# A change to a kernel

A Trainium2 kernel in Tile for eight cores. Each change is traced through the code before it is run; then its result is given, and at the end why.

## The inputs

From the reference program:

~~~python
D_MODEL = 2048
BATCH = 1
SEQ = 256
DEPTH = 2
CTX_LEN = 256
GRID_W = 64
MIX_WIDTH = D_MODEL
F_GROUPS = 4
F_WIDTH = MIX_WIDTH // 4
F_GDIM = F_WIDTH // F_GROUPS
POOL_WINDOWS = (2, 4, 8, 16)
P_GROUPS = len(POOL_WINDOWS)
P_WIDTH = MIX_WIDTH // 4
P_GDIM = P_WIDTH // P_GROUPS
RET_WIDTH = MIX_WIDTH // 2
RET_HEADS = 8
RET_DK = RET_WIDTH // RET_HEADS
RET_CHUNK = 128
N_BRANCH = 3
ROPE_BASE = 10000.0
EPS = 1e-6
F_X_OFF = 0
F_G_OFF = F_X_OFF + F_WIDTH
P_X_OFF = F_G_OFF + F_WIDTH
P_G_OFF = P_X_OFF + P_WIDTH
R_Q_OFF = P_G_OFF + P_WIDTH
R_K_OFF = R_Q_OFF + RET_WIDTH
R_V_OFF = R_K_OFF + RET_WIDTH
R_G_OFF = R_V_OFF + RET_WIDTH
MG_OFF = R_G_OFF + RET_WIDTH
IN_WIDTH = MG_OFF + N_BRANCH * D_MODEL
kernel_name = "hybrid_fourier_pool_retention_dit"
_drawn_inputs = setup_float32
def setup_float32(seed: int = 0) -> dict:
    key = jax.random.key(0)
    ks = jax.random.split(key, 20)
    f32 = jnp.float32
    D = D_MODEL
    def nrm(k, shape, scale):
        return jax.random.normal(k, shape, f32) * scale
    base_decay = (5.0 + jnp.arange(RET_HEADS, dtype=f32)) * math.log(2.0)
    return {
        "x": nrm(ks[0], (BATCH, SEQ, D), 1.0),
        "c": nrm(ks[1], (BATCH, D), 1.0),
        "ctx": nrm(ks[2], (BATCH, CTX_LEN, D), 1.0),
        "c_ctx": nrm(ks[3], (D,), 1.0),
        "w_ada": nrm(ks[4], (DEPTH, D, 3 * D), D ** -0.5),
        "b_ada": nrm(ks[5], (DEPTH, 3 * D), 0.01),
        "norm_g": 1.0 + nrm(ks[6], (DEPTH, D), 0.02),
        "w_in": nrm(ks[7], (DEPTH, D, IN_WIDTH), D ** -0.5),
        "w_fourier": nrm(ks[8], (DEPTH, F_GROUPS, F_GDIM, F_GDIM), F_GDIM ** -0.5),
        "w_pool": nrm(ks[9], (DEPTH, P_GROUPS, P_GDIM, P_GDIM), P_GDIM ** -0.5),
        "pool_scale": 1.0 + nrm(ks[10], (DEPTH, P_WIDTH), 0.02),
        "ret_decay_logit": base_decay[None, None, :] + nrm(ks[11], (DEPTH, 2, RET_HEADS), 0.1),
        "w_up_fourier": nrm(ks[12], (DEPTH, F_WIDTH, D), F_WIDTH ** -0.5),
        "w_up_pool": nrm(ks[13], (DEPTH, P_WIDTH, D), P_WIDTH ** -0.5),
        "w_up_ret": nrm(ks[14], (DEPTH, RET_WIDTH, D), RET_WIDTH ** -0.5),
        "w_out": nrm(ks[15], (DEPTH, D, D), D ** -0.5),
        "final_norm_g": 1.0 + nrm(ks[16], (D,), 0.02),
    }
def setup_float32(seed=0):
    import zlib
    import numpy as np
    out = dict(_drawn_inputs(seed))
    spreads = {}
    factors = {'b_ada': 3.219, 'norm_g': 2.99, 'pool_scale': 7.593, 'final_norm_g': 2.909}
    for name, (base, spread) in spreads.items():
        noise = np.random.default_rng([zlib.crc32(name.encode()), seed]).standard_normal(out[name].shape)
        drawn = base * np.exp(spread * noise) if base else spread * noise
        out[name] = __import__('jax').numpy.asarray(drawn.astype(out[name].dtype))
    for name, factor in factors.items():
        out[name] = (out[name] * factor).astype(out[name].dtype)
    return out
def setup_inputs():
    return {k: jnp.asarray(v).astype(jnp.bfloat16) for k, v in setup_float32(0).items()}
~~~

## The kernel

This version passes the check below. Parts that the changes do not touch are left out, as marked.

~~~python
import math
import ml_dtypes
import numpy as np
from concourse import mybir
import concourse.bass as bass
ALL = ("core_a", "core_b", "hbm")
BF = mybir.dt.bfloat16
F32 = mybir.dt.float32
ACT = mybir.ActivationFunctionType
OP = mybir.AluOpType
AX = mybir.AxisListType
RG = [list(range(8))]
# ... lines 13 to 15 left out
DK = 128
# ... lines 17 to 24 left out
def _constants():
# ... lines 26 to 32 left out
    flag = np.zeros((8, 128, 2), np.float32)
    for r in range(8):
        if r < 4:
            a0, a1 = np.cos(ang_n) / 16, -np.sin(ang_n) / 16
            b_mat[r, :, 0] = np.cos(ang_c) / math.sqrt(128)
            b_mat[r, :, 1] = np.sin(ang_c) / math.sqrt(128)
            flag[r, :, 0] = 1.0
        else:
# ... lines 41 to 45 left out
            flag[r, :, 1] = 1.0
        a = np.concatenate([a0, a1], axis=1)
        a_mat[r] = a.reshape(2, 128, 512).transpose(1, 0, 2)
    cols = np.stack([N - 1 - c, N - 1 - 128 - c, c, 128 + c], axis=1)
    inv = 10000.0 ** (-np.arange(32) / 32.0)
    pos = np.stack([t // 64, t % 64])
    d = np.arange(128)
    ang = pos[d // 64] * inv[d % 32][:, None]
    rot = np.zeros((128, 128))
    for x in range(128):
        if (x % 64) < 32:
            rot[x, x + 32] = -1
        else:
            rot[x, x - 32] = 1
    cf = np.concatenate([cols, np.cos(ang), np.sin(ang)], axis=1)
    cb = np.concatenate([rot.T, np.eye(128), np.ones((128, 128))], axis=1)
    return dict(
        a=a_mat.reshape(8 * 128, 1024).astype(bf),
        b=b_mat.reshape(8 * 128, 384).astype(bf),
        flag=flag.reshape(8 * 128, 2),
        cf=np.ascontiguousarray(cf, np.float32),
        cb=np.ascontiguousarray(cb).astype(bf),
    )
def kernel(tc, ins, outs):
    with (
        tc.sbuf_pool(name="cst", bufs=1) as cp,
        tc.sbuf_pool(name="wk", bufs=1) as wk,
        tc.sbuf_pool(name="wts", bufs=1) as wp,
        tc.psum_pool(name="ps", bufs=1) as pp,
        tc.manual_schedule(engines={mybir.EngineType.PE, mybir.EngineType.SP}),
    ):
        _body(tc, ins, outs, cp, wk, wp, pp)
def _body(tc, ins, outs, cp, wk, wp, pp):
    nc = tc.nc
# ... lines 80 to 88 stand in the diff
    av = [ins["w_ada"][l].rearrange("(k p) c -> p k c", p=128) for l in range(2)]
    def mmt(shape=(128, 512), dt=F32):
        return pp.tile(list(shape), dt, name="mm", tag="mm", bufs=5)
    def aux(shape, dt=F32):
        return pp.tile(list(shape), dt, name="aux", tag="aux", bufs=3)
    def w256(dt=BF, shape=(128, 16, 256), name="w256"):
        return wp.tile(list(shape), dt, name=name, tag="w256", bufs=8)
    def wkt(shape, dt, name, bufs=1):
        return wk.tile(list(shape), dt, name=name, tag=name, bufs=bufs)
    SYNC = mybir.DependencyInfo(mybir.DependencyClass.Sync, mybir.DependencyReason.DATA)
    chain = []
    def ld2(t, src, col, w):
# ... lines 101 to 157 stand in the diff
        ld2(rg, wv[l], pid * 128 + 5120, 128)
        ld2(fg, wv[l], fpo + 512, 128)
    gw, upw, outw = {}, {}, {}
    def load_gate(l, b):
        t = gw[l, b] = w256(name="wgate")
        ld2(t, wv[l], pid * 256 + 6144 + b * 2048, 256)
    def load_up(l):
        t = upw[l] = w256(name="wup")
        ld(t[:, 0:4, :], ins["w_up_fourier"][l].rearrange("(k p) c -> p k c", p=128))
        ld(t[:, 4:8, :], ins["w_up_pool"][l].rearrange("(k p) c -> p k c", p=128))
        ld(t[:, 8:16, :], ins["w_up_ret"][l].rearrange("(k p) c -> p k c", p=128))
    def load_out(l):
        t = outw[l] = w256(name="wout")
# ... lines 171 to 211 stand in the diff
        t = wkt([128, w], F32, f"nt{w}", 2)
        V.tensor_scalar(xx[:], in_, 1.0 / n, EPS, OP.mult, OP.add)
        V.tensor_scalar(out.bitcast(i32), xx[:].bitcast(i32), 1, None, OP.logical_shift_right)
        V.tensor_scalar(out.bitcast(i32), out.bitcast(i32), -1, 0x5F3759DF, OP.mult, OP.add)
        for _ in range(2):
            V.tensor_tensor(t[:], out, out, OP.mult)
            V.scalar_tensor_tensor(t[:], t[:], -0.5, xx[:], OP.mult, OP.mult)
            V.scalar_tensor_tensor(out, t[:], 1.5, out, OP.add, OP.mult)
    def row_of(cols):
        dg = wkt([128, 2, 128], F32, "dg", 2)
        rb = aux([128, 256])
        for tt in range(2):
            V.tensor_scalar(dg[:, tt], idf[:], cols[:, tt : tt + 1], None, OP.mult)
        for tt in range(2):
            PE.matmul(rb[:, tt * 128 : (tt + 1) * 128], lhsT=onef[:], rhs=dg[:, tt], start=True, stop=True)
        return rb
    def ag(dst, src, stream, pat="R p f -> S p R f"):
        with tc.collective(replica_groups=RG, shared_outs=[dst], sems=1, stream=stream) as cc:
            (recv,) = cc.sems
            inc = cc.remote_dma_broadcast_einops(dst, src, remote_sem=recv, repeat=pat)
            cc.wait_inc(recv, inc, acquire=[dst])
    idf = cp.tile([128, 128], F32, name="idf")
    onef = cp.tile([128, 128], F32, name="onef")
    V.memset(onef[:], 1.0)
    V.tensor_copy(idf[:], idb)
    colp = aux([128, 80], BF)
# ... lines 238 to 244 stand in the diff
    nlg = cp.tile([128, 4], F32, name="nlg")
    lsc = cp.tile([128, 1], F32, name="lsc")
    V.memset(lsc[:], -0.5 * math.log(DK))
    V.tensor_scalar(lx[:], lgt[:], -1.0, None, OP.mult)
    V.tensor_tensor(lx[:], lx[:], lgt[:], OP.min)
    S.activation(l1[:], lx[:], ACT.Exp)
    V.tensor_scalar(l1[:], l1[:], 1.0, None, OP.add)
    S.activation(l1[:], l1[:], ACT.Ln)
# ... lines 253 to 314 stand in the diff
            dst = hT[:, k, s * 256 : (s + 1) * 256]
            src = tps[k // 4][:, k % 4]
            shift = modg[:, k // 2, (k % 2) * 2 + s : (k % 2) * 2 + s + 1]
            if k % 2:
                S.activation(dst, src, ACT.Identity, bias=shift, scale=a0[:, k, s : s + 1])
            else:
                V.tensor_scalar(dst, src, a0[:, k, s : s + 1], shift, OP.mult, OP.add)
    mod = [cp.tile([128, 3, 2, 2], F32, name=f"mod{l}") for l in range(2)]
    col = cp.tile([128, 80], F32, name="col")
    def gemv_mm(l, j):
        ps = aux([128, 2, 2])
        for dt in range(2):
            for k in range(16):
                PE.matmul(
                    ps[:, dt, :],
                    lhsT=ada[l, j][:, k, dt * 128 : (dt + 1) * 128],
                    rhs=sc[:, :, k],
                    start=k == 0,
                    stop=k == 15,
                )
        return ps
# ... lines 336 to 353 stand in the diff
    a0v = a0[:].rearrange("p (r t) v -> p r t v", t=2)
    for v in range(2):
        V.scalar_tensor_tensor(a0v[:, :, :, v], mg[:, :, 1, :, v], 1.0, g0, OP.add, OP.mult)
    modulate(0, tps0)
    def channel_matrices():
        for l in range(2):
            ps = aux([128, 2, 128])
            PE.matmul(ps[:, 0], lhsT=cB[:, 0], rhs=wfp[:, l, 0], start=True, stop=False)
            PE.matmul(ps[:, 0], lhsT=cB[:, 2], rhs=wfp[:, l, 1], start=False, stop=True)
            PE.matmul(ps[:, 1], lhsT=cB[:, 1], rhs=wfp[:, l, 0], start=True, stop=True)
            b = cp.tile([128, 2, 128], BF, name=f"bm{l}")
            V.tensor_copy(b[:], ps[:])
            bmat.append(b)
            p = cp.tile([128, 1], F32, name=f"psc{l}")
            V.tensor_scalar(p[:], col[:, 76 + l : 77 + l], flag[:, 1:2], flag[:, 0:1], OP.mult, OP.add)
            psc.append(p)
    def own_residual():
        for s in range(2):
            tp = aux([128, 2, 256], BF)
            for dt in range(2):
                for tt in range(2):
                    PE.transpose(
                        tp[:, dt, tt * 128 : (tt + 1) * 128], xown[:, s, tt, dt * 128 : (dt + 1) * 128], idb
                    )
            t = cp.tile([128, 2, 256], BF, name=f"xTo{s}")
            V.tensor_copy(t[:], tp[:])
            xTo.append(t)
    def colmm(w, h, n):
        ps = mmt((128, n))
        for k in range(16):
            PE.matmul(ps[:], lhsT=w(k), rhs=h(k), start=k == 0, stop=k == 15)
        return ps
    def rope_a(ps):
        kb = wkt([128, 256], BF, "ropeb", 2)
        S.activation(kb[:], ps, ACT.Copy)
        t1 = wkt([128, 256], F32, "rope1", 2)
        V.tensor_tensor(t1[:], ps, cos, OP.mult)
        return kb, t1
    def rope_b(kb, t1, name):
        rp = aux([128, 256])
        PE.matmul(rp[:], lhsT=rot, rhs=kb[:], start=True, stop=True)
        t2 = wkt([128, 256], F32, "rope2", 1)
        V.tensor_tensor(t2[:], rp[:], sin, OP.mult)
        o = wkt([128, 256], BF, name, 1)
        V.tensor_tensor(o[:], t1[:], t2[:], OP.add)
        return o
    def state_mm(l, ktok, vtok):
        kd = wkt([128, 2, 2, 128], BF, "kd", 1)
        for jt in range(2):
            for d in range(2):
                V.tensor_scalar(kd[:, d, jt], ktok(jt), dcol[l][:, 2 * d + jt : 2 * d + jt + 1], None, OP.mult)
        def rest():
            sp = aux([128, 2, 128])
            for d in range(2):
                for jt in range(2):
                    PE.matmul(sp[:, d], lhsT=kd[:, d, jt], rhs=vtok(jt), start=jt == 0, stop=jt == 1)
            st = wkt([128, 2, 128], BF, "state", 1)
# ... lines 411 to 418 stand in the diff
                sp[:, jt * 256 : (jt + 1) * 256], lhsT=kT[:, jt * 128 : (jt + 1) * 128], rhs=qT[:], start=True, stop=True
            )
        pm = wkt([128, 512], BF, "pm", 1)
        V.tensor_tensor(pm[:], sp[:], dmask[l][:], OP.mult)
        if state is not None:
            qd = wkt([128, 2, 256], BF, "qd", 1)
            for d in range(2):
                V.tensor_tensor(qd[:, d], qT[:], drow[l][:, d], OP.mult)
        ua = aux([128, 512])
        for tt in range(2):
            PE.matmul(ua[:], lhsT=uv[:, tt, 0:128], rhs=cA[:, tt, :], start=tt == 0, stop=tt == 1)
        uab = wkt([128, 512], BF, "uab", 1)
        S.activation(uab[:], ua[:], ACT.Copy)
        yield
        op = aux([128, 256])
        for jt in range(2):
            PE.matmul(
                op[:],
                lhsT=uv[:, jt, 128:256],
                rhs=pm[:, jt * 256 : (jt + 1) * 256],
                start=jt == 0,
                stop=state is None and jt == 1,
            )
        if state is not None:
            for d in range(2):
                PE.matmul(op[:], lhsT=state[:, d], rhs=qd[:, d], start=False, stop=d == 1)
        sq = wkt([128, 256], BF, "sqo", 1)
        S.activation(sq[:], op[:], ACT.Square)
        zf = aux([128, 256])
        for t in range(2):
            PE.matmul(zf[:], lhsT=bmat[l][:, t], rhs=uab[:, t * 256 : (t + 1) * 256], start=t == 0, stop=t == 1)
        yield
        so = aux([128, 2])
        for tt in range(2):
# ... lines 453 to 465 stand in the diff
            for k in range(16):
                PE.matmul(ps[:], lhsT=gw[l, b][:, k, dt * 128 : (dt + 1) * 128], rhs=h(k), start=k == 0, stop=k == 15)
                if k == 7:
                    yield
            S.activation(tg[:, b, dt, :], ps[:], ACT.Tanh, scale=0.5)
            yield
    def run(gen, n=10**6):
        for _ in range(n):
            if next(gen, StopIteration) is StopIteration:
                return
    def up(l, gz, tg, gm, dts, streams):
        for g, dtg in enumerate(dts):
            m = wkt([128, len(dtg), 256], BF, f"m{len(dtg)}", 2)
            for i, dt in enumerate(dtg):
                ps = mmt((128, 2, 256))
                pr = mmt((128, 256))
                for dst, k0, k1 in ((ps[:, 0], 0, 4), (ps[:, 1], 4, 8), (pr[:], 8, 16)):
                    for k in range(k0, k1):
                        rhs = gz[:, k, 0:256] if k < 8 else gz[:, k - 8, 256:512]
                        PE.matmul(
                            dst, lhsT=upw[l][:, k, dt * 128 : (dt + 1) * 128], rhs=rhs, start=k == k0, stop=k == k1 - 1
                        )
                t0 = wkt([128, 256], BF, "mt0", 2)
                t1 = wkt([128, 256], BF, "mt1", 2)
                t2 = wkt([128, 256], BF, "mt2", 2)
                V.scalar_tensor_tensor(t0[:], tg[:, 0, dt], 1.0, ps[:, 0], OP.add, OP.mult)
                V.scalar_tensor_tensor(t1[:], tg[:, 1, dt], 1.0, ps[:, 1], OP.add, OP.mult)
                V.tensor_tensor(t0[:], t0[:], t1[:], OP.add)
                V.scalar_tensor_tensor(t2[:], tg[:, 2, dt], 1.0, pr[:], OP.add, OP.mult)
                V.tensor_tensor(m[:, i], t0[:], t2[:], OP.add)
            ag(gm[g][:], m[:].rearrange("p a b -> p (a b)"), streams[g])
            yield
    gh = [cp.tile([128, 2, 2], F32, name=f"gh{l}") for l in range(2)]
    a1 = cp.tile([128, 2, 2], F32, name="a1")
    def out0(s, gm, x1, ssg, stream):
        ps = mmt((128, 2, 256))
        sq = wkt([128, 2, 256], BF, "qd", 1)
        for dt in range(2):
            for j, k in enumerate(list(range(0, 16, 2)) + list(range(1, 16, 2))):
                PE.matmul(
                    ps[:, dt],
                    lhsT=outw[0][:, k, dt * 128 : (dt + 1) * 128],
# ... lines 508 to 511 left out
        for dt in range(2):
            V.scalar_tensor_tensor(x1[:, dt], ps[:, dt], gh[0][:, dt, s : s + 1], xTo[s][:, dt], OP.mult, OP.add)
            S.activation(sq[:, dt], x1[:, dt], ACT.Square)
        yield
        pss = aux([128, 2])
        for tt in range(2):
            for dt in range(2):
                PE.matmul(
                    pss[:, tt : tt + 1],
                    lhsT=sq[:, dt, tt * 128 : (tt + 1) * 128],
                    rhs=oneb[:, 0:1],
                    start=dt == 0,
                    stop=dt == 1,
                )
        ssp = wkt([128, 2], F32, f"ssp{s}", 1)
        V.tensor_copy(ssp[:], pss[:])
        ag(ssg[:], ssp[:], stream)
    def norm1(s, ssg, x1, gx, stream):
        rr = wkt([128, 2], F32, "rrn", 2)
        V.tensor_reduce(rr[:], ssg[:].rearrange("p r t -> p t r"), AX.X, OP.add)
        rq = wkt([128, 2], F32, "rrm", 2)
        rsqrt(rq[:], rr[:], D)
        yield
        rb = row_of(rq)
        pay = wkt([128, 2, 256], BF, f"pay{s}", 1)
        t = wkt([128, 2, 256], F32, "hn", 1)
        for dt in range(2):
            V.scalar_tensor_tensor(t[:, dt], x1[:, dt], a1[:, dt, s : s + 1], rb[:], OP.mult, OP.mult)
            V.tensor_scalar(pay[:, dt], t[:, dt], mod[1][:, 0, dt, s : s + 1], None, OP.add)
        ag(gx[:], pay[:].rearrange("p a b -> p (a b)"), stream)
    def gbuf(tag, w=512):
        return cp.tile([128, 8, w], BF, name=tag, tag=tag, bufs=1)
    gz = [gbuf("gB"), gbuf("gA")]
    gmx = gbuf("gC")
    gmc = [gbuf(f"gm1{d}", 256) for d in range(2)]
    x1 = [cp.tile([128, 2, 256], F32, name=f"x1{s}") for s in range(2)]
    tg = [cp.tile([128, 3, 2, 256], BF, name=f"tg{s}") for s in range(2)]
# ... lines 549 to 558 stand in the diff
    S.activation(kTc[:], kps[:, 0:256], ACT.Copy)
    rk = rope_a(kps[:, 256:512])
    qps = colmm(lambda k: wq[:, k, :], hj, 512)
    qTc = wkt([128, 256], BF, "qT0")
    S.activation(qTc[:], qps[:, 0:256], ACT.Copy)
    rq_ = rope_a(qps[:, 256:512])
    kTx = rope_b(*rk, "kT1")
    uv = wkt([128, 4, 256], BF, "uv")
    def uvmm(t, lhs, w, dst, eng):
        ps = mmt((128, 256))
        for k in range(16):
            PE.matmul(ps[:], lhsT=lhs(k), rhs=w(k), start=k == 0, stop=k == 15)
        if eng:
            V.tensor_copy(dst, ps[:])
        else:
            S.activation(dst, ps[:], ACT.Copy)
    for t in range(4):
        uvmm(
            t,
            lambda k: hT[:, k, t * 128 : (t + 1) * 128],
            lambda k: uvk[:, k, 0:256],
            uv[:, t],
            t % 2,
        )
        if t == 0:
            qTx = rope_b(*rq_, "qT1")
        if t == 1:
            ktp = aux([128, 2, 128], BF)
            for jt in range(2):
                PE.transpose(ktp[:, jt], kTc[:, jt * 128 : (jt + 1) * 128], idb)
            st0 = state_mm(0, lambda jt: ktp[:, jt], lambda jt: uv[:, jt, 128:256])
        if t == 2:
            channel_matrices()
    ps = colmm(lambda k: wrg[:, k, :], hj, 512)
    srg = wkt([128, 512], BF, "srg")
# ... lines 594 to 601 stand in the diff
    ORD = [(b, dt) for b in range(3) for dt in range(2)]
    gx_f = gates(0, lambda k: hT[:, k, 256:512], tg[1], ORD)
    gc_f = gates(0, lambda k: hT[:, k, 0:256], tg[0], ORD)
    next(mx)
    run(gx_f, 1)
    next(mx)
    run(gx_f, 2)
    run(mx)
    next(mc)
    run(gx_f, 1)
    next(mc)
    run(gx_f, 1)
    next(mc)
    run(gx_f, 2)
    run(mc)
    run(gx_f)
    own_residual()
    run(up(0, gz[1], tg[1], [gmx], [(0, 1)], "d"))
    run(gc_f, 2)
    gemv_out(0, 2, gemv_mm(0, 2))
    V.tensor_scalar(gh[0][:], mod[0][:, 2], 0.5, None, OP.mult)
    run(gc_f, 4)
    gemv_out(1, 1, gemv_mm(1, 1))
    gemv_out(1, 2, gemv_mm(1, 2))
    V.tensor_scalar(gh[1][:], mod[1][:, 2], 0.5, None, OP.mult)
    for dt in range(2):
        V.tensor_scalar(a1[:, dt], mod[1][:, 1, dt], 1.0, col[:, 78 + dt : 79 + dt], OP.add, OP.mult)
    ox = out0(1, lambda k: gmx[:, k // 2, (k % 2) * 256 : (k % 2) * 256 + 256], x1[1], ssg[1], "b")
    next(ox)
    run(gc_f, 1)
    run(ox)
    gemv_out(1, 0, gemv_mm(1, 0))
    run(gc_f, 3)
    gxb = gbuf("gA")
    nx = norm1(1, ssg[1], x1[1], gxb, "a")
    next(nx)
    run(gc_f, 1)
    run(nx)
    run(gc_f)
    run(up(0, gz[0], tg[0], gmc, [(0,), (1,)], "cd"))
    uvk, wq, wrg, wfg = p1w[1]
    hx = lambda k: gxb[:, k // 2, (k % 2) * 256 : (k % 2) * 256 + 256]
    kps = colmm(lambda k: uvk[:, k, 256:384], hx, 256)
    rk = rope_a(kps[:])
    qps = colmm(lambda k: wq[:, k, :], hx, 256)
    rq_ = rope_a(qps[:])
    kTx = rope_b(*rk, "kT1")
    uv = wkt([128, 4, 256], BF, "uv")
    for t in range(2):
        uvmm(t, lambda k: hx(k)[:, t * 128 : (t + 1) * 128], lambda k: uvk[:, k, 0:256], uv[:, t], 0)
        if t == 0:
            qTx = rope_b(*rq_, "qT1")
    oc = out0(0, lambda k: gmc[k % 2][:, k // 2, :], x1[0], ssg[0], "b")
    next(oc)
    ps = colmm(lambda k: wrg[:, k, :], hx, 256)
    srg = wkt([128, 512], BF, "srg")
    S.activation(srg[:, 0:256], ps[:], ACT.Silu)
    run(oc)
    ps = colmm(lambda k: wfg[:, k, :], hx, 256)
    sfg = wkt([128, 512], BF, "sfg")
    S.activation(sfg[:, 0:256], ps[:], ACT.Silu)
    ORD1 = [(b, dt) for dt in range(2) for b in range(3)]
    g1 = gates(1, hx, tg[1], ORD1)
    run(g1, 2)
    gcb = gbuf("gB")
    nx = norm1(0, ssg[0], x1[0], gcb, "c")
    next(nx)
    run(g1, 1)
    run(nx)
    run(g1, 3)
    gr = wkt([128, 256], F32, "grow")
    rb = row_of(gh[1][:, :, 1])
    V.tensor_copy(gr[:], rb[:])
    x1t = wk.tile([128, 2, 256], F32, name="x1t", tag="x1t", bufs=1)
    for tt in range(2):
        tp = aux([128, 256])
        for dt in range(2):
            PE.transpose(tp[:, dt * 128 : (dt + 1) * 128], x1[1][:, dt, tt * 128 : (tt + 1) * 128], idf[:])
        V.tensor_copy(x1t[:, tt], tp[:])
    hc = lambda k: gcb[:, k // 2, (k % 2) * 256 : (k % 2) * 256 + 256]
    for t in range(2):
        uvmm(t, lambda k: hc(k)[:, t * 128 : (t + 1) * 128], lambda k: uvk[:, k, 128:384], uv[:, 2 + t], 0)
# ... lines 684 to 691 stand in the diff
    run(g1, 1)
    next(mx)
# ... lines 694 to 727 stand in the diff
~~~

## The check

Each version is built for the chip and then run in the instruction-level simulator with its race detector on. The run must end, and the outputs must be finite and agree with the reference within bounds. A version can fail by a data race, a semaphore race, a deadlock, NaN or inf, wrong values, a read of memory that it has not written, or a refusal by the build. The simulator fills memory that was never written with NaN and refuses most reads of bytes that still belong to an earlier tile. Tile gives a tile its slot at its first write; tiles of one tag take their slots in the order in which the code first writes them, while other ready work may be reordered; a deadlock over slots is found when the kernel is built.

## Change 1, to the kernel above

~~~diff
--- before.py
+++ after.py
@@ -80,9 +80,6 @@
     V, S, PE, SP, G = nc.vector, nc.scalar, nc.tensor, nc.sync, nc.gpsimd
     K = _constants()
     cten = {n: nc.inline_tensor(a, name="cst" + n) for n, a in K.items()}
-    pid = SP.partition_id()
-    pid4 = pid % 4
-    fpo = pid * 128 + (pid // 4) * 512
     i32 = mybir.dt.int32
     x_in, ctx_in = ins["x"], ins["ctx"]
     wv = [ins["w_in"][l].rearrange("(k p) c -> p k c", p=128) for l in range(2)]
@@ -101,57 +98,55 @@
         for h in range(2):
             ks = slice(h * 8, h * 8 + 8)
             ld(t[:, ks], src[:, ks, bass.ds(col, w)])
-    def ld(out, in_, depth=2):
+    def ld(out, in_, depth=2, after=None):
         i = SP.dma_start(out=out, in_=in_)
         if len(chain) >= depth:
             tc.add_manual_dep(i.ins, chain[-depth].ins.name, SYNC, reason="bounded DMA queue")
+        if after is not None:
+            tc.add_manual_dep(i.ins, after.ins.name, SYNC, reason="the gather goes first")
         chain.append(i)
         return i
     cb = cp.tile([128, 384], BF, name="cb")
     rot, idb, oneb = cb[:, 0:128], cb[:, 128:256], cb[:, 256:384]
     stage = cp.tile([80, 128], BF, name="stage")
     raw = [w256(shape=(128, 2, 2048), name="raw") for _ in range(2)]
+    for tt in range(2):
+        ld(raw[0][:, tt, :], ctx_in[0, tt * 128 : (tt + 1) * 128, :])
+    pid = SP.partition_id()
+    pid4 = pid % 4
+    fpo = pid * 128 + (pid // 4) * 512
     lgt = cp.tile([128, 4], BF, name="lgt")
+    cf = cp.tile([128, 516], F32, name="cf")
+    ccol, cos, sin = cf[:, 0:4], cf[:, 4:260], cf[:, 260:516]
     S.dma_start(out=stage[0:16, :], in_=ins["c"][0].rearrange("(k p) -> k p", p=128))
     S.dma_start(out=stage[16:32, :], in_=ins["c_ctx"].rearrange("(k p) -> k p", p=128))
     S.dma_start(out=cb[:], in_=cten["cb"][:, :])
     S.dma_start(out=lgt[:], in_=ins["ret_decay_logit"].rearrange("l d h -> (l d h)").partition_broadcast(128))
-    S.dma_start(out=stage[32:64, :], in_=ins["norm_g"].rearrange("l (k p) -> (l k) p", p=128))
-    cf = cp.tile([128, 516], F32, name="cf")
-    ccol, cos, sin = cf[:, 0:4], cf[:, 4:260], cf[:, 260:516]
-    S.dma_start(out=cf[:, 0:4], in_=cten["cf"][:, 0:4])
-    for tt in range(2):
-        ld(raw[0][:, tt, :], ctx_in[0, tt * 128 : (tt + 1) * 128, :])
     ada = {}
-    def load_ada(l, j):
+    def load_ada(l, j, depth=2):
         t = ada[l, j] = w256(name="ada")
         for h in range(2):
-            ld(t[:, h * 8 : h * 8 + 8], av[l][:, h * 8 : h * 8 + 8, bass.ds(pid * 256 + j * 2048, 256)])
-    load_ada(0, 1)
-    load_ada(0, 0)
-    for l in range(2):
-        for j in range(3):
-            SP.dma_start(
-                out=stage[64 + l * 6 + j * 2 : 66 + l * 6 + j * 2, :],
-                in_=ins["b_ada"][l, bass.ds(pid * 256 + j * 2048, 256)].rearrange("(k p) -> k p", p=128),
-            )
-    for l in range(2):
-        SP.dma_start(
-            out=stage[76 + l : 77 + l, :],
-            in_=ins["pool_scale"][l, bass.ds(pid4 * 128, 128)].rearrange("(k p) -> k p", p=128),
-        )
+            ld(t[:, h * 8 : h * 8 + 8], av[l][:, h * 8 : h * 8 + 8, bass.ds(pid * 256 + j * 2048, 256)], depth)
+    load_ada(0, 1, 3)
+    SP.dma_start(
+        out=stage[64:76, :].rearrange("(m k) p -> m k p", k=2),
+        in_=ins["b_ada"].rearrange("l (j c) -> (l j) c", j=3)[:, bass.ds(pid * 256, 256)].rearrange(
+            "m (k p) -> m k p", p=128
+        ),
+    )
+    load_ada(0, 0, 3)
+    for tt in range(2):
+        ld(raw[1][:, tt, :], x_in[0, tt * 128 : (tt + 1) * 128, :], 3)
+    SP.dma_start(out=stage[76:78, :], in_=ins["pool_scale"][:, bass.ds(pid4 * 128, 128)])
     SP.dma_start(out=stage[78:80, :], in_=ins["norm_g"][1, bass.ds(pid * 256, 256)].rearrange("(k p) -> k p", p=128))
-    for tt in range(2):
-        ld(raw[1][:, tt, :], x_in[0, tt * 128 : (tt + 1) * 128, :])
     p1w = [None, None]
-    def load_p1(l):
+    def load_p1(l, after=None):
         uvk = wp.tile([128, 16, 384], BF, name="uvk", tag="uvk", bufs=1)
         q, rg, fg = (wp.tile([128, 16, 128], BF, name=n, tag="w128", bufs=4) for n in ("wq", "wrg", "wfg"))
         p1w[l] = uvk, q, rg, fg
         for h in range(2):
             ks = slice(h * 8, h * 8 + 8)
-            ld(uvk[:, ks, 256:384], wv[l][:, ks, bass.ds(pid * 128 + 3072, 128)])
-        yield
+            ld(uvk[:, ks, 256:384], wv[l][:, ks, bass.ds(pid * 128 + 3072, 128)], 2 if l else 4, after)
         ld2(q, wv[l], pid * 128 + 2048, 128)
         ld2(uvk[:, :, 128:256], wv[l], pid * 128 + 4096, 128)
         ld2(uvk[:, :, 0:128], wv[l], fpo, 128)
@@ -171,41 +166,6 @@
         src = ins["w_out"][l].rearrange("(k p) c -> p k c", p=128)
         for h in range(2):
             ld(t[:, h * 8 : h * 8 + 8], src[:, h * 8 : h * 8 + 8])
-    lp = load_p1(0)
-    next(lp)
-    for _ in lp:
-        pass
-    SP.dma_start(out=cf[:, 4:516], in_=cten["cf"][:, 4:516])
-    cA = cp.tile([128, 2, 512], BF, name="cA")
-    cB = cp.tile([128, 3, 128], BF, name="cB")
-    flag = cp.tile([128, 2], F32, name="flag")
-    SP.dma_start(out=cA[:].rearrange("p a b -> p (a b)"), in_=cten["a"][bass.ds(pid * 128, 128), :])
-    SP.dma_start(out=cB[:].rearrange("p a b -> p (a b)"), in_=cten["b"][bass.ds(pid * 128, 128), :])
-    SP.dma_start(out=flag[:], in_=cten["flag"][bass.ds(pid * 128, 128), :])
-    wfp = cp.tile([128, 2, 2, 128], BF, name="wfp")
-    for l in range(2):
-        for n, w in enumerate(("w_fourier", "w_pool")):
-            SP.dma_start(out=wfp[:, l, n], in_=ins[w][l, bass.ds(pid4, 1)].rearrange("a p c -> p (a c)"))
-    for b in range(3):
-        load_gate(0, b)
-    load_up(0)
-    xown = wkt([128, 2, 2, 256], BF, "x1t")
-    for s, src in enumerate((ctx_in, x_in)):
-        ld(xown[:, s], src[0, :, bass.ds(pid * 256, 256)].rearrange("(t p) c -> p t c", p=128))
-    load_ada(0, 2)
-    load_ada(1, 1)
-    load_ada(1, 2)
-    load_out(0)
-    load_ada(1, 0)
-    lp = load_p1(1)
-    for _ in lp:
-        pass
-    fgrow = cp.tile([128, 256], BF, name="fgrow")
-    SP.dma_start(out=fgrow[:], in_=ins["final_norm_g"][bass.ds(pid * 256, 256)].partition_broadcast(128))
-    for b in range(3):
-        load_gate(1, b)
-    load_up(1)
-    load_out(1)
     def rsqrt(out, in_, n):
         w = out.shape[-1]
         xx = wkt([128, w], F32, f"nx{w}", 2)
@@ -238,7 +198,19 @@
     PE.transpose(colp[:, 0:32], stage[0:32, :], idb[0:32, 0:32])
     sc = cp.tile([128, 2, 16], BF, name="sc")
     S.activation(sc[:].rearrange("p a b -> p (a b)"), colp[:, 0:32], ACT.Silu)
+    S.dma_start(out=cf[:, 0:4], in_=cten["cf"][:, 0:4])
+    S.dma_start(out=stage[32:64, :], in_=ins["norm_g"].rearrange("l (k p) -> (l k) p", p=128))
     dmask, drow, dcol, bmat, psc, xTo = [], [], [], [], [], []
+    scr = cp.tile([128, 4, 512], F32, name="scr", tag="gC", bufs=1)
+    scd = cp.tile([128, 2, 2, 256], i32, name="scd", tag="gB", bufs=1)
+    G.iota(scd[:, 0], [[-128, 2], [1, 256]], base=0, channel_multiplier=-1)
+    G.iota(scd[:, 1, 0], [[1, 256]], base=1, channel_multiplier=0)
+    G.iota(scd[:, 1, 1], [[-1, 256]], base=256, channel_multiplier=0)
+    dif, crow, du, dw = (scr[:, i] for i in range(4))
+    G.tensor_copy(dif, scd[:, 0].rearrange("p a b -> p (a b)"))
+    G.tensor_scalar(du, dif, 0.0, None, OP.max)
+    G.tensor_scalar(dw, dif, 0.0, None, OP.min)
+    G.tensor_copy(crow, scd[:, 1].rearrange("p a b -> p (a b)"))
     lx = cp.tile([128, 4], F32, name="lx")
     l1 = cp.tile([128, 4], F32, name="l1")
     lg = cp.tile([128, 4], F32, name="lg")
@@ -253,62 +225,40 @@
     V.tensor_scalar(lg[:], lgt[:], 0.0, None, OP.min)
     V.tensor_tensor(lg[:], lg[:], l1[:], OP.subtract)
     V.tensor_scalar(nlg[:], lg[:], -1.0, None, OP.mult)
-    scr = cp.tile([128, 4, 512], F32, name="scr", tag="gC", bufs=1)
-    scd = cp.tile([128, 2, 2, 256], i32, name="scd", tag="gB", bufs=1)
-    G.iota(scd[:, 0], [[-128, 2], [1, 256]], base=0, channel_multiplier=-1)
-    G.iota(scd[:, 1, 0], [[1, 256]], base=1, channel_multiplier=0)
-    G.iota(scd[:, 1, 1], [[-1, 256]], base=256, channel_multiplier=0)
-    dif, crow, du, dw = (scr[:, i] for i in range(4))
-    G.tensor_copy(dif, scd[:, 0].rearrange("p a b -> p (a b)"))
-    G.tensor_scalar(du, dif, 0.0, None, OP.max)
-    G.tensor_scalar(dw, dif, 0.0, None, OP.min)
-    G.tensor_copy(crow, scd[:, 1].rearrange("p a b -> p (a b)"))
-    for l in range(2):
-        m = cp.tile([128, 512], F32, name=f"dm{l}")
-        V.tensor_scalar(m[:], du, lg[:, 2 * l : 2 * l + 1], None, OP.mult)
-        V.scalar_tensor_tensor(m[:], dw, nlg[:, 2 * l + 1 : 2 * l + 2], m[:], OP.mult, OP.add)
-        S.activation(m[:], m[:], ACT.Exp, bias=lsc[:, 0:1])
-        for jt in range(2):
-            dg_ = m[:, jt * 384 : jt * 384 + 128]
-            V.scalar_tensor_tensor(dg_, idf[:], DK**-0.5, dg_, OP.mult, OP.add)
-        dmask.append(m)
-        r = cp.tile([128, 2, 256], F32, name=f"dr{l}")
-        w = cp.tile([128, 4], F32, name=f"dc{l}")
-        for d in range(2):
-            g1_ = lg[:, 2 * l + d : 2 * l + d + 1]
-            S.activation(r[:, d], crow[:, d * 256 : d * 256 + 256], ACT.Exp, scale=g1_, bias=lsc[:, 0:1])
-            S.activation(w[:, 2 * d : 2 * d + 2], ccol[:, 2 * d : 2 * d + 2], ACT.Exp, scale=g1_)
-        drow.append(r)
-        dcol.append(w)
     hT = cp.tile([128, 16, 512], BF, name="hT")
     ssq = cp.tile([128, 4], F32, name="ssq")
     rsx = cp.tile([128, 4], F32, name="rsx")
-    def prep(s):
+    sqh = cp.tile([128, 4, 2], F32, name="sqh")
+    def squares(s):
         for tt in range(2):
             t = s * 2 + tt
-            junk = hT[:, t * 4 : t * 4 + 4, :].rearrange("p a b -> p (a b)")
-            src = raw[s][:, tt, :]
-            if s and tt:
-                S.activation(junk, src, ACT.Square, accum_out=ssq[:, t : t + 1])
-            else:
-                V.tensor_tensor_reduce(junk, src, src, 1.0, 0.0, OP.mult, OP.add, ssq[:, t : t + 1])
+            for h in range(2):
+                if h and not s:
+                    continue
+                cs = slice(h * 1024, (h + 1) * 1024) if s else slice(0, 2048)
+                w = cs.stop - cs.start
+                junk = hT[:, t * 4 : t * 4 + 4, :].rearrange("p a b -> p (a b)")[:, cs]
+                src = raw[s][:, tt, cs]
+                if h:
+                    S.activation(junk, src, ACT.Square, accum_out=sqh[:, t, h : h + 1])
+                else:
+                    V.tensor_tensor_reduce(
+                        junk, src, src, 1.0, 0.0, OP.mult, OP.add, sqh[:, t, 0:1] if s else ssq[:, t : t + 1]
+                    )
+    def normal(s):
+        if s:
+            V.tensor_tensor(ssq[:, 2:4], sqh[:, 2:4, 0], sqh[:, 2:4, 1], OP.add)
         rsqrt(rsx[:, 2 * s : 2 * s + 2], ssq[:, 2 * s : 2 * s + 2], D)
         for tt in range(2):
             t = s * 2 + tt
-            src = raw[s][:, tt, :]
-            if s and tt:
-                S.activation(src, src, ACT.Copy, scale=rsx[:, t : t + 1])
-            else:
-                V.tensor_scalar(src, src, rsx[:, t : t + 1], None, OP.mult)
-    def transposes(s):
-        tps = []
+            V.tensor_scalar(raw[s][:, tt, :], raw[s][:, tt, :], rsx[:, t : t + 1], None, OP.mult)
+    def transposes(s, tps):
         for k4 in range(4):
-            tp = mmt((128, 4, 256), BF)
+            tp = tps[k4]
             for kk in range(4):
                 for tt in range(2):
                     k = k4 * 4 + kk
                     PE.transpose(tp[:, kk, tt * 128 : (tt + 1) * 128], raw[s][:, tt, k * 128 : (k + 1) * 128], idb)
-            tps.append(tp)
         return tps
     def modulate(s, tps):
         for k in range(16):
@@ -336,18 +286,71 @@
     def gemv_out(l, j, ps):
         c0 = 64 + l * 6 + j * 2
         for s in range(2):
-            V.tensor_tensor(mod[l][:, j, :, s], ps[:, :, 1 - s], col[:, c0 : c0 + 2], OP.add)
-    prep(0)
+            w = V.tensor_tensor(mod[l][:, j, :, s], ps[:, :, 1 - s], col[:, c0 : c0 + 2], OP.add)
+        return w
+    squares(0)
+    def tables():
+        for l in range(2):
+            m = cp.tile([128, 512], F32, name=f"dm{l}")
+            V.tensor_scalar(m[:], du, lg[:, 2 * l : 2 * l + 1], None, OP.mult)
+            V.scalar_tensor_tensor(m[:], dw, nlg[:, 2 * l + 1 : 2 * l + 2], m[:], OP.mult, OP.add)
+            S.activation(m[:], m[:], ACT.Exp, bias=lsc[:, 0:1])
+            for jt in range(2):
+                dg_ = m[:, jt * 384 : jt * 384 + 128]
+                V.scalar_tensor_tensor(dg_, idf[:], DK**-0.5, dg_, OP.mult, OP.add)
+            dmask.append(m)
+            r = cp.tile([128, 2, 256], F32, name=f"dr{l}")
+            w = cp.tile([128, 4], F32, name=f"dc{l}")
+            for d in range(2):
+                g1_ = lg[:, 2 * l + d : 2 * l + d + 1]
+                S.activation(r[:, d], crow[:, d * 256 : d * 256 + 256], ACT.Exp, scale=g1_, bias=lsc[:, 0:1])
+                S.activation(w[:, 2 * d : 2 * d + 2], ccol[:, 2 * d : 2 * d + 2], ACT.Exp, scale=g1_)
+            drow.append(r)
+            dcol.append(w)
+    tables()
+    normal(0)
     ps1 = gemv_mm(0, 1)
+    ps0 = gemv_mm(0, 0)
     colp2 = aux([128, 80], BF)
     PE.transpose(colp2[:, :], stage[:, :], idb[0:80, 0:80])
     V.tensor_copy(col[:], colp2[:])
     gemv_out(0, 1, ps1)
-    tps0 = transposes(0)
-    gemv_out(0, 0, gemv_mm(0, 0))
+    modw = gemv_out(0, 0, ps0)
+    tps0 = transposes(0, [mmt((128, 4, 256), BF) for _ in range(4)])
     modg = cp.tile([128, 8, 8], F32, name="modg")
     ag(modg[:], mod[0][:, 0:2].rearrange("p a b c -> p (a b c)"), "a")
-    prep(1)
+    load_p1(0, modw)
+    SP.dma_start(out=cf[:, 4:516], in_=cten["cf"][:, 4:516])
+    cA = cp.tile([128, 2, 512], BF, name="cA")
+    cB = cp.tile([128, 3, 128], BF, name="cB")
+    flag = cp.tile([128, 2], F32, name="flag")
+    SP.dma_start(out=cA[:].rearrange("p a b -> p (a b)"), in_=cten["a"][bass.ds(pid * 128, 128), :])
+    SP.dma_start(out=cB[:].rearrange("p a b -> p (a b)"), in_=cten["b"][bass.ds(pid * 128, 128), :])
+    SP.dma_start(out=flag[:], in_=cten["flag"][bass.ds(pid * 128, 128), :])
+    wfp = cp.tile([128, 2, 2, 128], BF, name="wfp")
+    for l in range(2):
+        for n, w in enumerate(("w_fourier", "w_pool")):
+            SP.dma_start(out=wfp[:, l, n], in_=ins[w][l, bass.ds(pid4, 1)].rearrange("a p c -> p (a c)"))
+    for b in range(3):
+        load_gate(0, b)
+    load_up(0)
+    xown = wkt([128, 2, 2, 256], BF, "x1t")
+    for s, src in enumerate((ctx_in, x_in)):
+        ld(xown[:, s], src[0, :, bass.ds(pid * 256, 256)].rearrange("(t p) c -> p t c", p=128))
+    load_ada(0, 2)
+    load_ada(1, 1)
+    load_ada(1, 2)
+    load_out(0)
+    load_ada(1, 0)
+    load_p1(1)
+    fgrow = cp.tile([128, 256], BF, name="fgrow")
+    SP.dma_start(out=fgrow[:], in_=ins["final_norm_g"][bass.ds(pid * 256, 256)].partition_broadcast(128))
+    for b in range(3):
+        load_gate(1, b)
+    load_up(1)
+    load_out(1)
+    squares(1)
+    normal(1)
     a0 = cp.tile([128, 16, 2], F32, name="a0")
     mg = modg[:].rearrange("p r (j t v) -> p r j t v", j=2, t=2)
     g0 = col[:, 32:48].rearrange("p (r t) -> p r t", t=2)
@@ -411,8 +414,8 @@
             S.activation(st[:], sp[:], ACT.Copy)
             return st
         return rest
-    def mixers(l, s, kT, qT, uv, srg, sfg, state, gz, stream):
-        z = wkt([128, 2, 256], BF, f"z{s}", 1)
+    def mixers(l, s, kT, qT, uv, srg, sfg, state, gz, streams):
+        z = wkt([128, len(gz), 2, 256 // len(gz)], BF, f"z{s}", 1)
         sp = aux([128, 512])
         for jt in range(2):
             PE.matmul(
@@ -453,13 +456,16 @@
             PE.matmul(so[:, tt : tt + 1], lhsT=sq[:, tt * 128 : (tt + 1) * 128], rhs=oneb[:, 0:1], start=True, stop=True)
         rr = wkt([128, 2], F32, "rrm", 2)
         rsqrt(rr[:], so[:], DK)
-        V.scalar_tensor_tensor(z[:, 0], zf[:], psc[l][:, 0:1], sfg, OP.mult, OP.mult)
+        halves = lambda ap: ap.rearrange("p (h n) -> p h n", h=len(gz))
+        V.scalar_tensor_tensor(z[:, :, 0], halves(zf[:]), psc[l][:, 0:1], halves(sfg), OP.mult, OP.mult)
         osr = wkt([128, 256], F32, "osr", 1)
         V.tensor_tensor(osr[:], op[:], srg, OP.mult)
         yield
         rb = row_of(rr)
-        V.tensor_tensor(z[:, 1], rb[:], osr[:], OP.mult)
-        ag(gz[:], z[:].rearrange("p a b -> p (a b)"), stream)
+        n = 256 // len(gz)
+        for i, g in enumerate(gz):
+            V.tensor_tensor(z[:, i, 1], rb[:, i * n : i * n + n], osr[:, i * n : i * n + n], OP.mult)
+            ag(g[:], z[:, i].rearrange("p a b -> p (a b)"), streams[i])
     def gates(l, h, tg, order):
         for b, dt in order:
             ps = mmt((128, 256))
@@ -549,10 +555,11 @@
     ssg = [cp.tile([128, 8, 2], F32, name=f"ssg{s}") for s in range(2)]
     uvk, wq, wrg, wfg = p1w[0]
     hj = lambda k: hT[:, k, :]
-    kps = aux([128, 512])
+    tps1 = [mmt((128, 4, 256), BF)] + [aux((128, 4, 256), BF) for _ in range(3)]
+    kps = mmt((128, 512))
     for k in range(16):
         PE.matmul(kps[:, 0:256], lhsT=uvk[:, k, 256:384], rhs=hT[:, k, 0:256], start=k == 0, stop=k == 15)
-    modulate(1, transposes(1))
+    modulate(1, transposes(1, tps1))
     for k in range(16):
         PE.matmul(kps[:, 256:512], lhsT=uvk[:, k, 256:384], rhs=hT[:, k, 256:512], start=k == 0, stop=k == 15)
     kTc = wkt([128, 256], BF, "kT0")
@@ -594,8 +601,8 @@
     S.activation(srg[:], ps[:], ACT.Silu)
     state = st0()
     sfg = wkt([128, 512], BF, "sfg")
-    mx = mixers(0, 1, kTx, qTx, uv[:, 2:4], srg[:, 256:512], sfg[:, 256:512], state, gz[1], "b")
-    mc = mixers(0, 0, kTc, qTc, uv[:, 0:2], srg[:, 0:256], sfg[:, 0:256], None, gz[0], "c")
+    mx = mixers(0, 1, kTx, qTx, uv[:, 2:4], srg[:, 256:512], sfg[:, 256:512], state, [gz[1]], "b")
+    mc = mixers(0, 0, kTc, qTc, uv[:, 0:2], srg[:, 0:256], sfg[:, 0:256], None, [gz[0]], "c")
     next(mx)
     ps = colmm(lambda k: wfg[:, k, :], hj, 512)
     S.activation(sfg[:], ps[:], ACT.Silu)
@@ -684,8 +691,8 @@
     st1 = state_mm(1, lambda jt: uv[:, 2 + jt, 128:256], lambda jt: uv[:, 2 + jt, 0:128])
     run(g1, 1)
     state = st1()
-    gzb = gbuf("gC")
-    mx = mixers(1, 1, kTx, qTx, uv[:, 0:2], srg[:, 0:256], sfg[:, 0:256], state, gzb, "b")
+    gzb = [gbuf(f"gm1{d}", 256) for d in range(2)]
+    mx = mixers(1, 1, kTx, qTx, uv[:, 0:2], srg[:, 0:256], sfg[:, 0:256], state, gzb, "bc")
     next(mx)
     run(g1, 1)
     next(mx)
@@ -694,34 +701,59 @@
     run(g1, 2)
     run(mx)
     run(g1)
-    gmb = [gbuf(f"gm1{d}", 256) for d in range(2)]
-    u1 = up(1, gzb, tg[1], gmb, [(0,), (1,)], "cd")
-    run(u1)
-    pso = [mmt((128, 256)) for _ in range(2)]
-    for d in range(2):
-        for tt in range(2):
-            for r in range(8):
-                PE.matmul(
-                    pso[tt][:],
-                    lhsT=gmb[d][:, r, tt * 128 : (tt + 1) * 128],
-                    rhs=outw[1][:, 2 * r + d, :],
-                    start=d == 0 and r == 0,
-                    stop=d == 1 and r == 7,
-                )
-    for tt in range(2):
+    scn = cp.tile([128, 2, 8, 256], BF, name="gmb", tag="gC", bufs=1)
+    gmb = [scn[:, d] for d in range(2)]
+    def up1(tt):
+        ts = slice(tt * 128, (tt + 1) * 128)
+        m = wkt([128, 2, 128], BF, "m1", 2)
+        for dt in range(2):
+            ps = mmt((128, 3, 128))
+            for b, k0, k1 in ((0, 0, 4), (1, 4, 8), (2, 8, 16)):
+                for k in range(k0, k1):
+                    PE.matmul(
+                        ps[:, b],
+                        lhsT=upw[1][:, k, dt * 128 : (dt + 1) * 128],
+                        rhs=gzb[tt][:, k % 8, (k // 8) * 128 : (k // 8) * 128 + 128],
+                        start=k == k0,
+                        stop=k == k1 - 1,
+                    )
+            t3 = wkt([128, 3, 128], BF, "mt3", 2)
+            V.scalar_tensor_tensor(t3[:], tg[1][:, :, dt, ts], 1.0, ps[:], OP.add, OP.mult)
+            V.tensor_tensor(t3[:, 0], t3[:, 0], t3[:, 1], OP.add)
+            V.tensor_tensor(m[:, dt], t3[:, 0], t3[:, 2], OP.add)
+        ag(gmb[tt], m[:].rearrange("p a b -> p (a b)"), "da"[tt])
+    def out1(tt):
+        pso = mmt((128, 256))
+        for k in range(16):
+            PE.matmul(
+                pso[:],
+                lhsT=gmb[tt][:, k // 2, (k % 2) * 128 : (k % 2) * 128 + 128],
+                rhs=outw[1][:, k, :],
+                start=k == 0,
+                stop=k == 15,
+            )
         x2 = wkt([128, 256], F32, "rope1", 2)
-        V.tensor_tensor(x2[:], pso[tt][:], gr[:], OP.mult)
+        V.tensor_tensor(x2[:], pso[:], gr[:], OP.mult)
         V.tensor_tensor(x2[:], x2[:], x1t[:, tt], OP.add)
         pay = wkt([128, 258], BF, "payf", 2)
         junk = wkt([128, 256], BF, "sqo", 1)
         S.activation(junk[:], x2[:], ACT.Square, accum_out=pay[:, 256:258].bitcast(F32))
         V.tensor_tensor(pay[:, 0:256], x2[:], fgrow[:], OP.mult)
         gf = wp.tile([128, 8, 258], BF, name="gf", tag="w256", bufs=8)
-        ag(gf[:].bitcast(F32), pay[:].bitcast(F32), "ab"[tt])
+        ag(gf[:].bitcast(F32), pay[:].bitcast(F32), "bc"[tt])
+        return gf
+    def store(tt, gf):
         rr = wkt([128, 1], F32, "rrf", 2)
         rq = wkt([128, 1], F32, "rqf", 2)
         V.tensor_reduce(rr[:], gf[:, :, 256:258].bitcast(F32).rearrange("p r t -> p t r"), AX.X, OP.add)
         rsqrt(rq[:], rr[:], D)
         ob = wp.tile([128, 8, 256], BF, name="ob", tag="w128", bufs=4)
-        V.tensor_scalar(ob[:], gf[:, :, 0:256], rq[:, 0:1], None, OP.mult)
+        V.tensor_scalar(ob[:, 0:5], gf[:, 0:5, 0:256], rq[:, 0:1], None, OP.mult)
+        S.activation(ob[:, 5:8], gf[:, 5:8, 0:256], ACT.Copy, scale=rq[:, 0:1])
         SP.dma_start(out=outs[0][0, tt * 128 : (tt + 1) * 128, :], in_=ob[:].rearrange("p a b -> p (a b)"))
+    up1(0)
+    up1(1)
+    gf0 = out1(0)
+    gf1 = out1(1)
+    store(0, gf0)
+    store(1, gf1)
~~~

### Trace

1. Hunks in order.
- `pid` moves below two raw[0] loads; `ld` gains `after`, `load_ada` gains `depth`.
- Six b_ada loads become one into stage[64:76], two pool_scale loads one into stage[76:78]; raw[1] follows ada(0,0).
- `load_p1` loses its `yield`; its first loads wait on `modw`, and later loads move below the modg gather.
- iota work moves up; decay tables become `tables()`; `prep` splits into `squares`/`normal` with new `sqh`.
- PSUM: gemv (0,0) runs before the transposes; `tps1` takes one mm and three aux tiles; kps moves aux to mm.
- Mixers write a list of gathers; `gzb` takes gm10/gm11, `scn` takes gC.
- The tail becomes `up1`, `out1`, `store`, with new tag mt3.

2. Names. `load_ada` closes over `pid`, and its first call follows the assignment. With no `yield`, `load_p1` runs when called and fills `p1w[0]` before `uvk, wq, wrg, wfg = p1w[0]`. `gemv_out` returns the last `w`, so `modw` is an instruction like the `i` in `chain`. `tables()` runs before dmask is read; `ccol` is written by the ACT-queue load and `cf[:, 4:516]` by SP, both traced ahead of their readers.

3. Can SP block on `modw` forever? `modw` needs ps0 and col. ps0 needs ada(0,0) and sc; col needs all 80 stage rows. Rows 0:32 and 32:64 come from the ACT queue; 64:76, 76:78 and 78:80 are issued on SP before the wait. None of them waits on load_p1. With depth 3, the fourth chained DMA waits on the first, the fifth on the second, always backwards. No cycle.

4. stage[64:76]. The destination is `rearrange("(m k) p -> m k p", k=2)`: m steps two partitions, k one. Row 64+2m+k with m=3l+j is the old 64+6l+2j+k, so the mapping is right: first row 64, middle (l=1,j=0,k=0) 70, last 75. Is the operand form right? The Trainium skill's DMA page says a non-leading SBUF dimension stepping whole partitions mis-addresses on the chip, although it builds and runs, and exempts a destination walked through a DGE shape register. Read that way, k=1 would land beyond stage's 256-byte row and leave row 65 unwritten. The split is contiguous (256 = 2 × 128), so a flat reading, or joining the two dimensions into 12 partitions, gives the right rows; the source (m step 2048, k step 128) has no such join. The printed lines do not show which form the lowering emits. This stays open as the main risk.

5. pool_scale: two rows with a dynamic column slice go to rows 76 and 77, as before. Every row of stage has a writer before `PE.transpose(colp2[:, :], stage[:, :]`.

6. PSUM. aux (three slots): colp is read by Silu, then ps1, ps0 and colp2; the fourth tile takes colp's slot after that read. mm (five): tps0 takes 0–3 and kps 4, because kps is written before tps1[0]. tps1[0] then needs tps0[0], freed by modulate(0), already required by the first kps matmul. The other three tps1 tiles need ps1, ps0 and colp2, all read by `gemv_out` and the col copy. qps takes a later freed mm slot. The second half of kps starts with first_mm in the same bank after the first half is complete; only bits are cleared, not data. No slot cycle.

7. squares. s=0: h=1 is skipped and the full 2048 columns accumulate in ssq[:,0] and ssq[:,1]. s=1: t=2 and t=3 put DVE halves in sqh[:,t,0] and ACT halves in sqh[:,t,1]; `normal(1)` reads sqh[:,2:4,·], all written. Junk lands in hT rows 8–15 before modulate(0) overwrites them; Tile orders that write pair. raw[1] is written before squares(1).

8. w256 first writes remain raw0, ada01, ada00, raw1, three gates, up. The ninth, ada02, takes ada01's slot, freed by gemv_mm(0, 1), whose inputs precede this SP point. out0 needs raw1, freed by transposes(1), which needs uvk, loaded earlier. It resolves.

9. Mixers. With one target, z is [128,1,2,256] and z[:,0] flattens to 512, matching gz. With two, z is [128,2,2,128], each half 256 for a [128,8,256] target. `halves(zf[:])`, `halves(sfg)` and z[:, :, 0] agree at [128,h,n]. The write to z[:,1,1] misses the z[:,0] bytes the first gather reads.

10. Buffer reuse. gm10/gm11 last held gmc, whose readers end with out0(0), before layer 1's mixer. gC goes scr, gmx, scn; gmx's reader is out0(1). scn is 2·8·256·2 = 8192 bytes, the slot size. Two gathers fill disjoint halves of one tile; `shared_outs=[dst]` takes an AP, as `gf[:].bitcast(F32)` already is. Peer readiness belongs to the collective. Streams: c carries norm1(0), then mixer half 1, then gf1, each causally after the previous; b, d and a likewise.

11. up1, tt=0, k=0: gzb[0][:,0,0:128]; k=7: row 7; k=8: row 0, columns 128:256; k=15: row 7. That is the old k<8 / k-8 split on 128 tokens. ps is 1536 bytes, one bank; its three groups run one after another. tg[1][:,:,dt,ts] is [128,3,128], matching ps and t3. One tensor input comes from PSUM. In out1, k=15 reads rank 7, dt=1, and outw row 15 = 2·7+1. Values hold.

12. store: DVE fills ob rows 0:5 and ACT 5:8 with a per-partition scale, allowed for ACTIVATE; both precede the store. gf0 and gf1 take two old w256 slots.

13. Space, with small tiles rounded to 32 bytes. wts: 65536+12288+16384 = 94208. cst: hT 16384, gA–gC 24576, gm1 8192, tg 6144, x1, dm and dr 4096 each, the rest about 13100, total near 80690. wk: near 35460 before, plus mt3 2·768 = 1536, total near 36990. The sum is about 211890 against 212992 (208 KiB): it fits with about 1.1 KB left, though the skill gives that limit as approximate.

14. Weighing: slots, waits, layouts and operands close. The riskiest new access is the partition-split write to stage[64:76]; its flat rows match `c0 = 64 + l * 6 + j * 2`, and every row then has a writer. If the lowering instead kept k inside the row, unwritten rows would show first as an uninitialised read. Space is next. The forecast is a pass, with those two doubts.

Verdict before the run: it passes the check (chance of passing: 74 in 100).

### Result

The version read memory that it had not written, or went out of bounds.

~~~text
concourse.bass_interp.WorkerFailure: Worker process crashed during simulation: 1 (exit code 1), 2 (exit code 1), 3 (exit code 1), 4 (exit code 1), 5 (exit code 1), 6 (exit code 1), 7 (exit code 1), 8 (exit code 1)
Worker 1 raised ValueError: stage_109: access pattern [[256, 6], [1, 256]] at element offset 8192, with 2-byte elements, spans bytes [0, 512) of each partition, counted from the tensor's first byte there, but the tensor's bytes there are [0, 256). On trn2 a run past the end does not wrap into the next partition: it lands on whatever is allocated after the tensor in the same one. Keep the access inside the tensor, or allocate one tensor that covers the whole range
(The other workers' errors are in this exception's `raised`, and on stderr.)
~~~

## Trying a fix

Step 4's row overrun: offset 8192 is row 64 of `stage`, and m steps 256 elements while k and p merge into `[1, 256]`, 512 bytes against 256. The repair needs one row per leading step: one load per k into adjacent rows, with `col` read in that order.

~~~diff
--- before.py
+++ after.py
@@ -129,10 +129,9 @@
             ld(t[:, h * 8 : h * 8 + 8], av[l][:, h * 8 : h * 8 + 8, bass.ds(pid * 256 + j * 2048, 256)], depth)
     load_ada(0, 1, 3)
-    SP.dma_start(
-        out=stage[64:76, :].rearrange("(m k) p -> m k p", k=2),
-        in_=ins["b_ada"].rearrange("l (j c) -> (l j) c", j=3)[:, bass.ds(pid * 256, 256)].rearrange(
-            "m (k p) -> m k p", p=128
-        ),
-    )
+    for k in range(2):
+        SP.dma_start(
+            out=stage[64 + k * 6 : 70 + k * 6, :],
+            in_=ins["b_ada"].rearrange("l (j c) -> (l j) c", j=3)[:, bass.ds(pid * 256 + k * 128, 128)],
+        )
     load_ada(0, 0, 3)
     for tt in range(2):
@@ -285,7 +284,7 @@
         return ps
     def gemv_out(l, j, ps):
-        c0 = 64 + l * 6 + j * 2
+        bias = col[:, 64:76].rearrange("p (k m) -> p k m", k=2)[:, :, l * 3 + j]
         for s in range(2):
-            w = V.tensor_tensor(mod[l][:, j, :, s], ps[:, :, 1 - s], col[:, c0 : c0 + 2], OP.add)
+            w = V.tensor_tensor(mod[l][:, j, :, s], ps[:, :, 1 - s], bias, OP.add)
         return w
     squares(0)
~~~

Each load now pairs six source rows of 128 elements with six adjacent rows of `stage`, so no access passes 256 bytes. Rows 64:70 and 70:76 cover all twelve. Column 64 + 6k + 3l + j receives the former bias value, and `gemv_out` reads the pair six columns apart. No tile grows. The early stop may hide a fault in the gathers or rewritten tail, which is the remaining doubt. Chance of passing: 77 in 100.

The patched version passed the check.

The pass confirms that the two loads and the changed `col` view agree in address and value, and that no later fault of the change stops the check; the patched version was not run on a chip. It cures the fault. It gives up part of the merge: two `b_ada` DMAs instead of one, still fewer than the former six. The two hunks were tested only together.

## Why change 1 failed

The deciding rule is in the Trainium skill's DMA page: an SBUF-side pattern takes its partition from dim 0 only, and later steps run on inside that partition. The six loads before the change kept to it, since each wrote two whole rows of `stage` through dim 0.

A chip would be harmed (not run): the page measures such data landing in unrelated SBUF bytes. Its exemption is a destination walked through a DGE shape register, which no printed line requests.

The trace in hindsight. Step 4 found the place and the rule, then left it open: "The printed lines do not show which form the lowering emits." Step 14 forecast a pass because "its flat rows match". The flat reading is the one the skill page rejects, so matching it closed nothing. For the same reason step 4's "so the mapping is right", step 5's "Every row of stage has a writer" and step 14's "layouts and operands close" and "every row then has a writer" are false: by that rule the merged load writes none of rows 65, 67, … 75.

Step 4 weighed only a join of m with k and noted that the source has none. It missed the join of k with p, which both sides allow. With that join or without it, k=1 stays in m's partition. The diff itself prints the `rearrange` and the 128-column `stage`.

Step 14 also expected unwritten rows to show first; the run stopped earlier, on the access past the row.

The second doubt, space in step 13, falls away: the patched version has the same tiles and fitted.

To carry over. When several small loads are merged into one DMA by rearranging an SBUF tile, and the destination is not walked through a DGE shape register, check that only dim 0 of the SBUF side moves between partitions and that the later dims stay within one row's bytes. A correct flat row mapping is no evidence.
